# A change to a kernel

A Trainium2 kernel in raw Bass. Each change is traced through the code before it is run; then its result is given, and at the end why.

## The inputs

From the reference program:

~~~python
D_MODEL = 1024
BATCH = 1
SEQ = 128
DEPTH = 1
DEC_BATCH = 1
DEC_SEQ = 512
PAST_LEN = 128
GRID_W = 64
N_HEADS_M = 8
HEAD_DIM_M = 128
D_MLSTM = N_HEADS_M * HEAD_DIM_M
CHUNK = 64
POOL_WINDOWS = (2, 4, 8, 16)
N_POOL_GROUPS = 4
POOL_GROUP_DIM = 128
D_POOL = N_POOL_GROUPS * POOL_GROUP_DIM
N_EXPERT_GROUPS = 4
EXPERTS_PER_GROUP = 4
N_EXPERTS = N_EXPERT_GROUPS * EXPERTS_PER_GROUP
D_EXPERT = 512
TOP_K_IN_GROUP = 2
IN_SPLITS = (D_MLSTM, D_MLSTM, D_MLSTM, D_MLSTM, 4 * N_HEADS_M, D_POOL, D_MODEL, D_MODEL)
D_IN = 4 * D_MLSTM + 4 * N_HEADS_M + D_POOL + 2 * D_MODEL
GATE_OFFSET = 4 * D_MLSTM
EPS = 1e-6
NEG = -1e30
kernel_name = "hybrid_mlstm_pool_hiermoe_diffusion_step"
~~~

The reference program's inputs, by name, type and shape:

~~~text
x_prompt: float32 [1, 128, 1024]
x_sample: float32 [1, 512, 1024]
state_C: float32 [1, 1, 2, 8, 128, 128]
state_n: float32 [1, 1, 2, 8, 128]
state_m: float32 [1, 1, 2, 8]
c: float32 [1, 1024]
c_ctx: float32 [1024]
w_mod: float32 [1, 1024, 6144]
b_mod: float32 [1, 6144]
g_norm1: float32 [1, 1024]
w_in: float32 [1, 1024, 6688]
b_in: float32 [1, 6688]
gn_gain: float32 [1, 1024]
w_pool_grp: float32 [1, 4, 128, 128]
pool_scale: float32 [1, 512]
w_proj_a: float32 [1, 1024, 1024]
w_proj_b: float32 [1, 512, 1024]
w_out: float32 [1, 1024, 1024]
g_norm2: float32 [1, 1024]
w_router_grp: float32 [1, 1024, 4]
b_router_grp: float32 [1, 4]
w_router_exp: float32 [1, 1024, 4, 4]
b_router_exp: float32 [1, 4, 4]
w_exp_gate: float32 [1, 16, 1024, 512]
w_exp_up: float32 [1, 16, 1024, 512]
w_exp_down: float32 [1, 16, 512, 1024]
g_final: float32 [1024]
~~~

## The kernel

This version passes the check below. Parts that the changes do not touch are left out, as marked.

~~~python
import concourse.bass as bass
from concourse import mybir
from contextlib import ExitStack
import numpy as np
F32 = mybir.dt.float32
F32R = mybir.dt.float32r
I32 = mybir.dt.int32
ALU = mybir.AluOpType
ACT = mybir.ActivationFunctionType
AX = mybir.AxisListType.X
P = 128
D = 1024
KT = D // P
TC, TL = 128, 512
T = TC + TL
NT = T // P
NL = TL // P
HALF = T // 2
H = 8
DH = 128
V1 = DH + 1
R16 = 2 * H
GP = 48
WIN = (2, 4, 8, 16)
NG = len(WIN)
GW, GR = 64, TL // 64
PAD = 8
CH = 2048
NRAW = 4
EG, EE = 4, 4
# ... lines 31 to 36 stand in the diff
ECH = 12
ERAW, ESPL = 4, 3
EPS = 1e-6
NEG = -1e30
SCALE = DH ** -0.5
N_MOD1 = 8
N_QK, N_V, N_U = 8, 4, 2
N_MOD2 = 16
N_O, N_G, N_B, N_A, N_OUT = 4, 8, 2, 4, 4
N_DENSE = N_MOD1 + N_QK + N_V + N_U + N_MOD2 + N_O + N_G + N_B + N_A + N_OUT
AT_QK = N_MOD1
AT_V = AT_QK + N_QK
# ... lines 49 to 55 left out
C_ID, C_ONE, C_FWD, C_BWD, C_STRICT, C_IOTA, C_NEGF, C_NEGB = (P * i for i in range(8))
# ... lines 57 to 62 left out
B_IN, B_MOD, G_1, G_2, G_F, G_N, P_S, W_END = 0, 52, 100, 108, 116, 124, 132, 136
class Steps:
    def __init__(self, eng, sem):
        self.eng, self.sem, self.base, self.n = eng, sem, 0, 0
    def on(self, ins):
        ins.then_inc(self.sem, 1)
        self.n += 1
    def wait(self):
        self.eng.wait_ge(self.sem, self.base + self.n)
    def do(self, ins):
        self.on(ins)
# ... lines 74 to 76 left out
def layer_kernel(nc, x_d, c_d, wst_d, wg_d, bg_d, col_d, wpool_d, wr_d, br_d, st_d, m0_d, cst_d,
                 rcnt_d, wexp_d, y_d, so_d, mo_d):
    ctx = ExitStack()
    with ctx:
# ... lines 81 to 84 left out
        def sem(name):
            return ctx.enter_context(nc.semaphore(name))
        cst = at("cst", 0, [P, C_END])
        ident, ones = cst[:, C_ID:C_ID + P], cst[:, C_ONE:C_ONE + P]
        iota = cst[:, C_IOTA:C_IOTA + P]
        eps = cst[:, C_EPS:C_EPS + 1]
        col = at("col", 4.25, [P, W_END])
        mod = at("mod", 4.875, [P, 48, 2])
        gain = at("gain", 5.25, [P, KT, 2])
# ... lines 94 to 115 left out
        hn = at("hn", 112, [P, KT, T])
        xT = at("xT", 132, [P, KT, T])
        rstd = at("rstd", 172.5, [P, T])
# ... lines 119 to 134 left out
        S = at("S", 51, [P, 20 * P])
# ... lines 136 to 150 left out
        CP = [at(f"CP{i}", TMP + 22.5 + 0.625 * i, [P, TC + 2 * PAD]) for i in range(2)]
# ... lines 152 to 156 left out
        xres = at("xres", 132, [P, KT, T])
        n2 = at("n2", 152, [P, KT, T])
        h2 = at("h2", 112, [P, KT, T])
        rs2 = at("rs2", 192.5, [P, T])
# ... lines 161 to 171 left out
        yh = at("yh", 96, [P, 2, D], F32R)
        yl = at("yl", 104, [P, 2, D], F32R)
        tkh = at("tkh", 152, [P, NT, D], F32R)
        tkl = at("tkl", 172, [P, NT, D], F32R)
# ... lines 176 to 184 left out
        t4 = at("t4", RT + 1.5, [P, NT, EE])
        t5 = at("t5", RT + 1.625, [P, NT, EE])
        t16 = at("t16", RT + 1.75, [P, NT, EG, EE])
        am = at("am", RT + 2.25, [P, NT + 1, NE])
        thr = at("thr", RT + 2.625, [P, 8])
        cum = at("cum", RT + 2.65625, [P, NT + 1, NE])
        lgT = at("lgT", 52, [EG + NE, T])
        yout = at("yout", 152, [P, KT, T])
        ps = ctx.enter_context(nc.psum_tensor("ps", [P, 8, 512], F32))
        def pair(e):
            return ps[:, 2 * (e % 4):2 * (e % 4) + 2, 0:HALF]
        def halves(ap):
# ... lines 197 to 204 stand in the diff
        blk_ready, blk_free = sem("blk_ready"), sem("blk_free")
        s_csil, s_sq, s_ssq, s_rstd, s_hn, s_hhi, s_hlo = (sem(n) for n in (
            "s_csil", "s_sq", "s_ssq", "s_rstd", "s_hn", "s_hhi", "s_hlo"))
        s_wgh, s_wgl, s_gps, s_gate, s_lsg, s_grow, s_gtok = (sem(n) for n in (
            "s_wgh", "s_wgl", "s_gps", "s_gate", "s_lsg", "s_grow", "s_gtok"))
        s_init, s_mrow, s_modT = sem("s_init"), sem("s_mrow"), sem("s_modT")
        s_pick, s_qst, s_kst, s_m, s_kw, s_sc, s_sev, s_tdg, s_exp, s_p, s_pv, s_nm = (
            sem(n) for n in ("s_pick", "s_qst", "s_kst", "s_m", "s_kw", "s_sc", "s_sev", "s_tdg",
                             "s_exp", "s_p", "s_pv", "s_nm"))
        m_free, qc5_free, qc1_free, pv6_free, pv7_free = (sem(n) for n in (
            "m_free", "qc5_free", "qc1_free", "pv6_free", "pv7_free"))
        s_o, s_hd, s_yh, s_yl = (sem(n) for n in ("s_o", "s_hd", "s_yh", "s_yl"))
        s_pool, s_ybh, s_mg, s_mgh, s_mgl, s_xr = (sem(n) for n in (
            "s_pool", "s_ybh", "s_mg", "s_mgh", "s_mgl", "s_xr"))
        s_sq2, s_ssq2, s_rs2, s_h2, s_lg, s_ex, s_am, s_rk, s_tkp, s_tk, s_tkl, s_cnt = (sem(n) for n in (
            "s_sq2", "s_ssq2", "s_rs2", "s_h2", "s_lg", "s_ex", "s_am", "s_rk", "s_tkp", "s_tk",
            "s_tkl", "s_cnt"))
        e_full = [sem(f"e_full{s}") for s in range(ERAW)]
        e_free = [sem(f"e_free{s}") for s in range(ERAW)]
        e_hi, e_mm = sem("e_hi"), sem("e_mm")
        e_th, e_act, e_sel, e_selp, e_selT, e_cmb, e_add, e_gat, e_aTp = (sem(n) for n in (
            "e_th", "e_act", "e_sel", "e_selp", "e_selT", "e_cmb", "e_add", "e_gat", "e_aTp"))
        e_xgh, e_xgl, e_aTh, e_aTl, e_yh, e_yl = (sem(n) for n in (
            "e_xgh", "e_xgl", "e_aTh", "e_aTl", "e_yh", "e_yl"))
        s_round = sem("s_round")
# ... lines 230 to 236 stand in the diff
        E_V, E_G8, E_U, E_O, E_Y, E_TH, E_PL, E_B, E_A, E_OUT, E_END = (
            16, 32, 33, 37, 45, 53, 69, 73, 81, 89, 97)
        CV, CU, CO, CTH, CB, CA, COUT = 8, 12, 14, 18, 26, 28, 32
        OFF_F, OFF_B = (0, 3 * P, 5 * P), (0, P, 3 * P)
        N_SMALL = 8
        HEAD_STEPS, PAIR_STEPS = 4, 18
        @block.sync
        def _(sp):
            smalls = [(cst[:, :], cst_d), (cin[:, :, :], c_d), (col[:, :], col_d),
                      (wgr[:, :, :], wg_d), (bg[:, :], bg_d), (m0[:, :], m0_d),
                      (wr[:, :, :], wr_d), (br[:, :], br_d)]
            assert len(smalls) == N_SMALL
            for dst, src in smalls:
                sp.dma_start(dst, src).then_inc(d_const, 16)
            for s in range(NRAW):
                sp.sem_inc(raw_free[s], 1)
            for s in range(ERAW):
                sp.sem_inc(e_free[s], 1)
# ... lines 255 to 265 stand in the diff
            for s in range(ERAW):
                if s == ERAW - 1:
                    sp.wait_ge(blk_ready, E_END)
                sp.dma_start(eraw[s][:, :], wexp_d[0, s, :, :]).then_inc(e_full[s], 16)
            sp.wait_ge(s_cnt, 1)
            rounds = sp.value_load(rounds_i[0:1, 0:1], min_val=1, max_val=ROUNDS)
            with sp.Fori(0, rounds) as r:
                with sp.Fori(0, NPAIR) as q:
                    n = r * NPAIR + q
                    for c in range(ERAW, ECH + ERAW):
# ... lines 276 to 283 stand in the diff
        @block.gpsimd
        def _(gp):
# ... lines 286 to 294 stand in the diff
                    gp.tensor_tensor(sq[:, 0, :], sq[:, 0, :], sq[:, k, :], ALU.add)\
                      .then_inc(done[1], 1)
            sum_squares(hn, (s_sq, s_sum1))
            gp.wait_ge(s_gtok, 1)
            gp.dma_start(stC[:, :, :, :], st_d).then_inc(d_st, 16)
            gp.wait_ge(blk_ready, E_O)
            def pick_rows(h):
                for d in range(2):
                    row = cst[0:R16, bass.ds(h + (C_ID + d * H), 1)]
                    gp.tensor_tensor(pick[d][:, :], ones[0:R16, :], row.broadcast_to([R16, P]),
                                     ALU.mult).then_inc(s_pick, 1)
            pick_rows(0)
            with gp.Fori(1, H) as h:
# ... lines 308 to 310 left out
            gp.dma_start(so_d, stC[:, :, :, :]).then_inc(s_sto, 16)
            gp.dma_start(mo_d, mlast[:, 2:3]).then_inc(s_sto, 16)
            gp.wait_ge(s_sto, 32)
            gp.dma_start(rcnt[:, :, :], rcnt_d).then_inc(d_pool, 16)
            gp.wait_ge(s_nm, H)
            gp.wait_ge(d_pool, 16)
            for g, w in enumerate(WIN):
                st.on(gp.memset(XP[0][:, :, :], 0.0))
                st.on(gp.memset(RP[0][:, :, :], 0.0))
                st.do(gp.memset(CP[0][:, :], 0.0))
                st.do(gp.tensor_copy(XP[0][:, :, PAD:PAD + GW],
                                     U[:, g, TC:T].rearrange("p (r c) -> p r c", c=GW)))
# ... lines 323 to 346 left out
                st.do(gp.tensor_tensor(mean_l, res, rcnt[:, g, TC:T].rearrange(
                    "p (r c) -> p r c", c=GW), ALU.mult))
                ul = U[:, g, TC:T].rearrange("p (r c) -> p r c", c=GW)
                st.do(gp.tensor_tensor(ul, mean_l, ul, ALU.subtract))
                st.do(gp.tensor_copy(CP[0][:, PAD:PAD + TC], U[:, g, 0:TC]))
                n, s, src = TC + 2 * PAD, 1, 0
# ... lines 353 to 357 left out
                cs = CP[src][:, PAD - w // 2:PAD - w // 2 + TC]
                st.do(gp.tensor_tensor(CP[1 - src][:, 0:TC], cs, rcnt[:, g, 0:TC], ALU.mult))
                st.do(gp.tensor_tensor(U[:, g, 0:TC], CP[1 - src][:, 0:TC], U[:, g, 0:TC],
                                       ALU.subtract))
            gp.dma_start(wpool[:, :, :], wpool_d).then_inc(d_wp, 16)
            gp.sem_inc(s_pool, 1)
            gp.wait_ge(s_mgl, KT)
            gp.dma_start(xres[:, :, :], x_d).then_inc(d_xr, 16)
            sum_squares(n2, (s_sq2, s_sum))
            gp.wait_ge(s_rs2, 1)
            for x in range(2):
# ... lines 369 to 375 stand in the diff
            st = Steps(act, a_steps)
# ... lines 377 to 401 stand in the diff
                           bias=bg[0:R16, :]).then_inc(s_gate, 1)
            act.activation(halves(gF[:, :]), ps[32:32 + R16, 6:8, 0:HALF], ACT.Identity,
                           bias=bg[32:32 + R16, :]).then_inc(s_gate, 1)
            act.wait_ge(s_lsg, 1)
            st.do(act.activation(gC[:, :], gC[:, :], ACT.Exp, scale=-1.0))
            act.activation(gC[:, :], gC[:, :], ACT.Ln, bias=cst[0:R16, C_ONE:C_ONE + 1])\
               .then_inc(s_gate, 1)
            with act.Fori(0, N_QK // NRAW) as i:
                for j in range(NRAW):
                    split_hi((j + 1) % NRAW, i + AT_QK // NRAW + (j + 1) // NRAW, (j + 1) % 2)
                    for b in range(2):
                        e = 2 * j + b
                        act.wait_ge(blk_ready, i * 8 + e + 1)
                        act.activation(halves(QK[:, i * 8 + e, :]), pair(e), ACT.Identity,
                                       bias=col[:, bass.ds(i * 8 + e + B_IN, 1)])\
                           .then_inc(blk_free, 1)
            def v_rows(v, e):
                act.wait_ge(blk_ready, e + 1)
                st.on(act.activation(Vt[:, 0:3, v, 0:DH], ps[:, 2 * (e % 4), 0:3 * P].rearrange(
# ... lines 421 to 424 left out
            for v in range(H):
                if v % 2 == 0:
                    c = AT_V + v // 2 + 1
                    split_hi(c % NRAW, c // NRAW, (v // 2 + 1) % 2)
                act.wait_ge(blk_ready, e + 1)
                act.activation(halves(vst[v % 2][:, :]), pair(e), ACT.Identity,
                               bias=col[:, 16 + v:17 + v]).then_inc(blk_free, 1)
# ... lines 432 to 439 left out
            st.on(act.activation(a_tok[:, :, :].rearrange("p t r -> p (t r)"), gps[:, 0:80], ACT.Copy))
            st.on(act.activation(wi_tok[:, 1:NT, :].rearrange("p t r -> p (t r)"), gps[:, 80:144],
                                 ACT.Exp))
            st.on(act.activation(em_tok[:, :, :].rearrange("p t r -> p (t r)"), gps[:, 144:224],
# ... lines 444 to 446 left out
            act.activation(ws_tok[:, :], ws_tok[:, :], ACT.Copy, scale=SCALE).then_inc(s_gtok, 1)
            for j in range(N_U):
                if j + 1 < N_U:
                    c = AT_U + j + 1
                    split_hi(c % NRAW, c // NRAW, (j + 1) % 2)
                for b in range(2):
                    e = E_U + 2 * j + b
                    act.wait_ge(blk_ready, e + 1)
                    act.activation(halves(U[:, 2 * j + b, :]), pair(e), ACT.Identity,
                                   bias=col[:, 24 + 2 * j + b:25 + 2 * j + b]).then_inc(blk_free, 1)
            act.wait_ge(s_gtok, 1)
            def scores_weights(i, hp, last=False):
                h, dg, off = i * 2 + hp, DG[hp], OFF[hp]
                def off_exp(d, j, o, t0, n):
                    act.activation(off[d][:, o:o + n], ps[:, 2 + d, t0:t0 + n], ACT.Exp,
                                   bias=a_tok[:, j + 1, bass.ds(h + d * H, 1)])
                def s_out(j):
# ... lines 464 to 466 left out
                    act.activation(S[:, o:o + n], ps[:, b, 0:n], ACT.Copy, scale=SCALE)\
# ... lines 468 to 480 left out
                for d in range(2):
                    act.activation(kw[hp][d][:, :], ps[:, 4, 2 * P:3 * P], ACT.Copy,
                                   scale=ws_tok[:, bass.ds(h + d * H, 1)]).then_inc(s_kw, 1)
# ... lines 484 to 500 left out
            with act.Fori(0, H // 2 - 1) as i:
# ... lines 502 to 512 left out
            split_hi(AT_O % NRAW, AT_O // NRAW, 0)
            final_state(i, 1)
            act.wait_ge(s_nm, H)
            for j in range(N_O):
                c = AT_O + j + 1
                split_hi(c % NRAW, c // NRAW, (j + 1) % 2)
                for b in range(2):
                    e, f = E_O + 2 * j + b, 2 * j + b
                    act.wait_ge(blk_ready, e + 1)
                    act.activation(halves(O[:, f, :]), pair(e), ACT.Tanh, scale=0.5,
                                   bias=col[:, 28 + f:29 + f]).then_inc(blk_free, 1)
                if j == 1:
                    act.wait_ge(s_hd, 1)
                    inv_rms(hss[:, :, :], hss[:, :, :], DH, s_o)
            act.wait_ge(blk_free, 4 + E_TH)
            with act.Fori(0, N_G // NRAW) as i:
                for j in range(NRAW):
                    c = AT_G + j + 1
                    split_hi(c % NRAW, i + c // NRAW, (j + 1) % 2)
                    for b in range(2):
                        f = 2 * j + b
                        act.wait_ge(blk_ready, i * 8 + E_TH + f + 1)
                        act.activation(halves(TH[:, i * 8 + f, :]), pair(E_TH + f), ACT.Tanh,
                                       scale=0.5, bias=col[:, bass.ds(i * 8 + 36 + f, 1)])\
                           .then_inc(blk_free, 1)
            for g in range(NG):
                act.wait_ge(blk_ready, E_PL + g + 1)
                act.activation(halves(ybh[:, g, :]), pair(E_PL + g), ACT.Copy,
                               scale=col[:, P_S + g:P_S + g + 1]).then_inc(s_ybh, 1)
            split_hi((AT_B + 1) % NRAW, (AT_B + 1) // NRAW, 1)
            for k in range(KT):
                act.activation(hhi[:, k, :], Y[:, k, :], ACT.Copy, scale=half_gn[:, k:k + 1])\
                   .then_inc(s_yh, 1)
            done = [E_B + 4, E_B + 8] + [E_A + 2 * j + 2 for j in range(6)]
            for j in range(N_A + N_OUT):
# ... lines 548 to 551 left out
                if j < 1 + N_A:
                    act.wait_ge(blk_ready, done[j])
                    split_hi(c % NRAW, c // NRAW, j % 2)
# ... lines 555 to 557 left out
                if j >= 1 + N_A:
                    act.wait_ge(blk_ready, done[j])
                    split_hi(c % NRAW, c // NRAW, j % 2)
            for k in range(KT):
                act.wait_ge(s_xr, k + 1)
                act.activation(n2[:, k, :], xres[:, k, :], ACT.Square).then_inc(s_sq2, 1)
            def expert_hi(c, n=0, used=True):
                act.wait_ge(e_full[c % ERAW], (n * (ECH // ERAW) + c // ERAW + 1) * 16)
                if used:
                    act.wait_ge(e_mm, n * ECH + c - ESPL + 1)
                act.activation(ehi[c % ESPL][:, :], eraw[c % ERAW][:, :], ACT.Copy)\
                   .then_inc(e_hi, 1)
# ... lines 570 to 580 stand in the diff
            def token_hi(t):
                act.wait_ge(s_tkp, t + 1)
                act.activation(tkh[:, t, :].rearrange("p (a n) -> p a n", a=2),
                               ps[:, 4 + 2 * (t % 2):6 + 2 * (t % 2), :], ACT.Copy)\
                   .then_inc(s_tk, 1)
            for t in range(2):
                token_hi(t)
            act.wait_ge(s_ex, 1)
            act.activation(t4[:, :, :], t4[:, :, :], ACT.Exp).then_inc(s_lg, 1)
            act.wait_ge(s_ex, 2)
            act.activation(r5[:, 4, :], r5[:, 4, :], ACT.Exp).then_inc(s_lg, 1)
            for t in range(2, NT):
# ... lines 593 to 599 left out
            def tanh_gate(x, n):
                act.wait_ge(e_mm, n * ECH + 4 * x + 4)
                act.activation(th[:, :], ps[:, 0, :], ACT.Tanh, scale=0.5).then_inc(e_th, 1)
# ... lines 603 to 606 left out
            def out_hi(x, n):
# ... lines 608 to 610 left out
                act.activation(yh[:, x, :].rearrange("p (a n) -> p a n", a=2), ps[:, 2:4, :],
                               ACT.Copy, scale=wslot[:, x:x + 1]).then_inc(e_yh, 1)
# ... lines 613 to 615 left out
            rounds = act.value_load(rounds_i[0:1, 0:1], min_val=1, max_val=ROUNDS)
            with act.Fori(0, rounds) as r:
                with act.Fori(0, NPAIR) as q:
                    n = r * NPAIR + q
# ... lines 620 to 631 left out
                    st_i.on(act.activation(flat[:, 0:1024].rearrange("p (a n) -> p a n", a=2),
                                           ps[:, 4:6, :], ACT.Copy))
                    st_i.on(act.activation(flat[:, 1024:2 * T], ps[:, 6, 0:2 * P], ACT.Copy))
# ... lines 635 to 644 left out
            for k in range(KT):
                act.wait_ge(e_add, rounds * (NPAIR * KT) + k + 1)
                act.activation(h2[:, k, :], xres[:, k, :], ACT.Square).then_inc(s_sqf, 1)
            act.wait_ge(s_ssf, 1)
            inv_rms(halves(rs2[:, :]), ps[:, 0:2, 0:HALF], D, s_rsf)
        @block.vector
        def _(dve):
# ... lines 652 to 660 left out
            dve.sem_inc(qc1_free, 1)
            dve.sem_inc(pv6_free, 1)
            dve.sem_inc(pv7_free, 1)
            dve.memset(csil[:, :, 0:2], 0.0).then_inc(s_csil, 1)
            dve.memset(csil[:, :, 4:6], 0.0).then_inc(s_csil, 1)
            dve.wait_ge(d_const, 16 * N_SMALL)
            dve.wait_ge(s_csil, 3)
            sl = csil[:, :, 2:4]
            st.do(dve.scalar_tensor_tensor(sl, sl, 1.0, cin[:, :, :], ALU.add, ALU.mult))
            dve.tensor_scalar(sl, sl, 0.5, None, ALU.mult).then_inc(s_csil, 1)
            st.on(dve.tensor_scalar(col[:, 28:52], col[:, 28:52], 0.5, None, ALU.mult))
            st.on(dve.tensor_scalar(half_gn[:, :], col[:, G_N:G_N + KT], 0.5, None, ALU.mult))
# ... lines 673 to 681 stand in the diff
                                    by(col[:, B_MOD:B_MOD + 16].unsqueeze(2), [P, 16, 2]), ALU.add))
# ... lines 683 to 703 stand in the diff
               .then_inc(s_lsg, 1)
            dve.wait_ge(s_gate, 3)
            st.wait()
            st.do(dve.tensor_tensor(gF[:, :], gB[:, :], gC[:, :], ALU.subtract))
            with dve.Fori(0, N_QK // NRAW) as i:
                for j in range(NRAW):
                    split_lo((j + 1) % NRAW, (j + 1) % 2, i * 4 + j + 1)
            split_lo((AT_V + 1) % NRAW, 1, CV + 1)
            mf, mb = cst[0:R16, C_MF:C_MF + 1], cst[0:R16, C_MB:C_MB + 1]
            segs = ((0, TC), (TC, T))
            def scans(dst_f, dst_b, src, initial, op):
                for (a, b), ini in zip(segs, initial):
                    st.on(dve.tensor_tensor_scan(dst_f[:, a:b], gOne[:, a:b], src[:, a:b], ini,
                                                 ALU.mult, op))
                    rev = slice(b - 1, a - 1 if a else None, -1)
                    st.on(dve.tensor_tensor_scan(dst_b[:, rev], gOne[:, rev], src[:, rev], ini,
                                                 ALU.mult, op))
                st.wait()
            def pick(dst, f, b):
                st.do(dve.tensor_scalar(f, f, mf, None, ALU.mult))
                st.do(dve.scalar_tensor_tensor(dst, b, mb, f, ALU.mult, ALU.add))
# ... lines 725 to 731 left out
            st.on(dve.tensor_scalar(negM[:, :], gB[:, :], -1.0, None, ALU.mult))
            st.on(dve.scalar_tensor_tensor(gC[:, :], gF[:, :], -1.0, gB[:, :], ALU.mult, ALU.subtract))
            for c, src in ((0, gB), (1, gF)):
                st.on(dve.tensor_scalar(mlast[:, 3:4], src[:, TC - 1:TC], mf, None, ALU.mult))
# ... lines 736 to 738 left out
            st.on(dve.tensor_tensor(mlast[:, 2:3], mlast[:, 0:1], mlast[:, 1:2], ALU.add))
            st.on(dve.tensor_scalar(gI[:, TC:T], negM[:, TC:T], m0[:, :], None, ALU.add))
            dve.tensor_scalar(gF[:, 0:TC], gA[:, 0:TC], mlast[:, 0:1], None, ALU.subtract)\
# ... lines 742 to 745 left out
            def exponents(i, hp):
                h = i * 2 + hp
                dve.wait_ge(s_m, h + 1)
                for d in range(2):
                    neg = cst[:, (C_NEGF, C_NEGB)[d]:(C_NEGF, C_NEGB)[d] + P]
                    for t in range(NT):
                        src = ps[:, 4, d * P:(d + 1) * P] if t == 0 else \
                            ps[:, 2 + d, (t - 1) * P:t * P]
                        ins = dve.scalar_tensor_tensor(
                            DG[hp][d][:, t, :], src, a_tok[:, t, bass.ds(h + d * H, 1)], neg,
                            ALU.add, ALU.min)
                    ins.then_inc(s_tdg, 1)
            def products(i, hp):
                h, dg, off = i * 2 + hp, DG[hp], OFF[hp]
                dve.wait_ge(s_sev, h * 5 + 5)
                for d in range(2):
# ... lines 762 to 765 left out
                    ins = dve.tensor_tensor(diag, diag, S[:, :].rearrange(
                        "p (j x) -> p j x", x=TL + P)[:, 0:NL, 0:P], ALU.mult)
                    if d == 1:
                        ins.then_inc(m_free, 1)
                    dve.tensor_tensor(dg[d][:, 0, :], dg[d][:, 0, :], S[:, 2048:2048 + P], ALU.mult)
                    for j in (range(0, 3), range(1, 4))[d]:
                        o = (OFF_F, OFF_B)[d][j - d]
                        t0, n = ((j + 1) * P, (3 - j) * P) if d == 0 else (0, j * P)
                        ins = dve.tensor_tensor(off[d][:, o:o + n], off[d][:, o:o + n],
                                                S[:, j * TL + t0:j * TL + t0 + n], ALU.mult)
                ins.then_inc(s_p, 1)
            def numerators(i, hp):
                h = i * 2 + hp
                dve.wait_ge(s_modT, h + 2)
                dve.tensor_tensor(mod[:, bass.ds(h * 4 + 16, 4), :],
                                  ps[:, 5, 0:8].rearrange("p (j c) -> p j c", c=2),
                                  by(col[:, bass.ds(h * 4 + B_MOD + 16, 4)].unsqueeze(2),
# ... lines 783 to 797 left out
            def outputs(i, hp, last=False):
# ... lines 799 to 815 left out
                if not last:
                    dve.tensor_copy(qst[:, :], QK[:, h + 1, TC:T]).then_inc(s_qst, 1)
                assert hs.n == HEAD_STEPS, hs.n
            dve.tensor_copy(qst[:, :], QK[:, 0, TC:T]).then_inc(s_qst, 1)
            exponents(0, 0)
            products(0, 0)
            with dve.Fori(0, H // 2 - 1) as i:
# ... lines 823 to 841 left out
            for t in range(NT):
                hv = Vt[:, t, :, 0:DH]
                st.do(dve.tensor_tensor(tmp, hv, hv, ALU.mult))
                ins = dve.tensor_reduce(hss[:, t, :], tmp, AX, ALU.add)
                if t < NT - 1:
                    st.do(ins)
                else:
                    ins.then_inc(s_hd, 1)
# ... lines 850 to 857 left out
            for k in range(KT):
# ... lines 859 to 861 left out
                st.on(dve.scalar_tensor_tensor(Y[:, k, 0:3 * P], O[:, k, 0:3 * P], 1.0,
# ... lines 863 to 866 left out
            with dve.Fori(0, N_G // NRAW) as i:
                for j in range(NRAW):
                    split_lo((AT_G + j + 1) % NRAW, (j + 1) % 2, i * 4 + CTH + j + 1)
            for g in range(NG):
                dve.wait_ge(s_ybh, g + 1)
                dve.scalar_tensor_tensor(halves(ybl[:, g, :]), pair(E_PL + g),
                                         col[:, P_S + g:P_S + g + 1], halves(f32(ybh[:, g, :])),
                                         ALU.mult, ALU.subtract).then_inc(blk_free, 1)
            split_lo((AT_B + 1) % NRAW, 1, CB + 1)
            for k in range(KT):
# ... lines 877 to 881 left out
                dve.scalar_tensor_tensor(halves(TH[:, k, :]), halves(TH[:, k, :]), 1.0, pair(e),
# ... lines 883 to 885 left out
            dve.tensor_scalar(half_gate[:, :, :], mod[:, 16:24, :], 0.5, None, ALU.mult)\
               .then_inc(v_steps, 1)
            st.n += 1
            for k in range(KT):
# ... lines 890 to 892 left out
                dve.scalar_tensor_tensor(halves(TH[:, KT + k, :]), halves(TH[:, KT + k, :]), 1.0,
# ... lines 894 to 907 left out
            dve.wait_ge(d_xr, 16)
            st.wait()
            for k in range(KT):
# ... lines 911 to 913 left out
                for j, (c, src, a, b) in enumerate(((0, pa[:, 0:TC], 0, TC),
                                                    (1, pa[:, TC:HALF], TC, HALF),
                                                    (1, pb[:, 0:HALF], HALF, T))):
                    st.on(dve.scalar_tensor_tensor(xres[:, k, a:b], src, half_gate[:, k, c:c + 1],
                                                   xres[:, k, a:b], ALU.mult, ALU.add))
# ... lines 919 to 929 left out
            st.do(dve.scalar_tensor_tensor(gain[:, :, :], mod[:, 32:40, :], 1.0,
                                           by(col[:, G_2:G_2 + KT].unsqueeze(2), [P, KT, 2]),
                                           ALU.add, ALU.mult))
            st.on(dve.memset(am[:, NT, :], 0.0))
            st.on(dve.memset(cum[:, 0, :], 0.0))
            dve.wait_ge(s_rs2, 1)
            for k in range(KT):
                dve.tensor_tensor(h2[:, k, :], xres[:, k, :], rs2[:, :], ALU.mult).then_inc(s_hn2, 1)
# ... lines 938 to 980 left out
            st.on(dve.tensor_tensor(t5[:, :, :], o1[:, :, :], o2[:, :, :], ALU.add))
# ... lines 982 to 996 left out
            st.on(dve.tensor_tensor(o1[:, :, :], o1[:, :, :], over(wa, EE), ALU.mult))
# ... lines 998 to 1024 left out
            def add_out(k, count, steps):
                dve.wait_ge(e_cmb, count)
                b = 2 + 2 * (k % 3)
                for c, src, a0, b0 in ((0, ps[:, b, 0:TC], 0, TC), (1, ps[:, b, TC:HALF], TC, HALF)):
                    steps.on(dve.scalar_tensor_tensor(xres[:, k, a0:b0], src,
                                                      mod[:, 40 + k, c:c + 1],
                                                      xres[:, k, a0:b0], ALU.mult, ALU.add))
                dve.scalar_tensor_tensor(xres[:, k, HALF:T], ps[:, b + 1, 0:HALF],
                                         mod[:, 40 + k, 1:2], xres[:, k, HALF:T],
                                         ALU.mult, ALU.add).then_inc(e_add, 1)
# ... lines 1035 to 1054 left out
            rounds = dve.value_load(rounds_i[0:1, 0:1], min_val=1, max_val=ROUNDS)
            with dve.Fori(0, rounds) as r:
                with dve.Fori(0, NPAIR) as q:
                    n = r * NPAIR + q
# ... lines 1059 to 1075 left out
                    out_lo(0, n)
                    act_lo(1, n)
                    expert_lo(12, n)
                    for a in range(2):
                        tokens_lo(a, n * 2 + 3 + a)
                    expert_lo(13, n)
                    expert_lo(14, n)
                    out_lo(1, n)
                    assert it.n == PAIR_STEPS, it.n
                dve.tensor_scalar(rank[:, :, :], rank[:, :, :], -float(SLOTS), None, ALU.add)\
                   .then_inc(s_round, 1)
# ... lines 1087 to 1096 stand in the diff
                return nc.tensor.matmul(out, lhsT, rhs, start=start, stop=stop)
            def three(groups, lh, ll, rh, rl, start, stop):
                for l, r, a, b in ((lh, rh, start, False), (lh, rl, False, False),
                                   (ll, rh, False, stop)):
                    for out, cut in groups:
                        last = mm(out, l, cut(r), a, b)
                return last
            def cut_half(a):
                return lambda r: r[:, a * HALF:(a + 1) * HALF]
            def block_out(e, wh, wl, kt, at_w, rh, rl, ready=None):
                groups = [(pair(e)[:, a, :], cut_half(a)) for a in range(2)]
                for k in range(kt):
# ... lines 1109 to 1122 left out
            def mod_chunk(slot, use, out, c2):
                pe.wait_ge(raw_full[slot], (use + 1) * 16)
                for k in range(KT):
                    last = mm(out, csil[:, k, 2 - 2 * c2:6 - 2 * c2],
                              raw[slot][:, k * 2 * P:(k + 1) * 2 * P],
                              k == 0 and c2 == 0, k == KT - 1 and c2 == 1)
                last.then_inc(raw_free[slot], 1)
            def square_sums(sq, summed, done):
                pe.wait_ge(summed, KT - 1)
                for a in range(2):
                    last = mm(ps[:, a, 0:HALF], ones, sq[:, 0, a * HALF:(a + 1) * HALF], True, True)
                last.then_inc(done, 1)
            pe.wait_ge(d_const, 16 * N_SMALL)
            pe.wait_ge(s_csil, 4)
            for c in range(N_MOD1):
# ... lines 1138 to 1145 stand in the diff
                                           ident[0:4, 0:4])
            last.then_inc(s_modT, 1)
            pe.wait_ge(s_wgl, 1)
            for k in range(KT):
                pe.wait_ge(s_hlo, k + 1)
                last = three([(ps[0:GP, 6 + a, 0:HALF], cut_half(a)) for a in range(2)],
                             wgh[:, k, :], wgl[:, k, :], hhi[:, k, :], hlo[:, k, :],
                             k == 0, k == KT - 1)
            last.then_inc(s_gps, 1)
            pe.wait_ge(s_gate, 2)
            with pe.Fori(0, N_QK // NRAW) as i:
                for j in range(NRAW):
                    dense(AT_QK + j, j % 2, 2 * j, i, per_i=8)
# ... lines 1159 to 1191 left out
            pe.wait_ge(d_st, 16)
            pe.wait_ge(s_init, 2)
            def scores(i, hp):
                h = i * 2 + hp
                first = isinstance(h, int) and h == 0
                pe.wait_ge(s_pick, h * 2 + 2)
                pe.wait_ge(m_free, h + 1)
                for d in range(2):
                    mm(ps[:, 2 + d, :], pick[d][:, :], negM[:, TC:T], True, True)
                for d in range(2):
                    mm(ps[:, 4, d * P:(d + 1) * P], pick[d][:, :], negM[:, 0:TC], True, True)
                pe.wait_ge(s_kst, h + 1)
                nc.tensor.transpose(ps[:, 4, 2 * P:3 * P], kst[:, 0:P], ident).then_inc(s_m, 1)
                if not first:
                    pe.wait_ge(s_mrow, h + 2)
                    pe.wait_ge(s_sev, h * 5)
                mm(ps[:, 0, 0:P], kst[:, 0:P], QK[:, h, 0:P], True, True).then_inc(s_sc, 1)
                if not first:
                    pe.wait_ge(qc1_free, h * 2 - 1)
                for j in range(NL):
                    if j:
                        pe.wait_ge(s_sev, h * 5 + j)
                    mm(ps[:, (j + 1) % 2, :], kst[:, (j + 1) * P:(j + 2) * P], QK[:, h, TC:T],
                       True, True).then_inc(s_sc, 1)
            def values(i, hp, last=False):
                h = i * 2 + hp
                def pv(t, bank, free):
                    pe.wait_ge(*free)
                    for d in range(2):
                        tiles = [t] if t == 0 else (range(1, t + 1), range(t, NT))[d]
                        for s in tiles:
# ... lines 1223 to 1230 left out
                            ins = mm(ps[:, bank, d * V1:(d + 1) * V1], w, Vt[:, s, h, :],
                                     s == tiles[0], s == tiles[-1])
                    ins.then_inc(s_pv, 1)
                pe.wait_ge(s_mrow, h + 3)
                pe.wait_ge(qc5_free, h * 3 + 1)
                for b in range(2):
                    ins = mm(ps[:, 5, 4 * b:4 * b + 4], mrow[:, b * P:(b + 1) * P], ident[0:4, 0:4],
                             True, True)
                ins.then_inc(s_modT, 1)
# ... lines 1240 to 1244 left out
                for t in range(NL):
# ... lines 1246 to 1249 left out
                    mm(ps[:, (5, 1)[t % 2], 0:2 * V1].rearrange("p (d n) -> p d n", n=V1),
# ... lines 1251 to 1256 left out
                for d in range(2):
                    ins = mm(ps[:, 7, d * V1:(d + 1) * V1], kw[hp][d][:, :], Vt[:, 0, h, :],
                             True, True)
                ins.then_inc(s_pv, 1)
# ... lines 1261 to 1267 left out
            with pe.Fori(0, H // 2 - 1) as i:
# ... lines 1269 to 1293 left out
            with pe.Fori(0, N_G // NRAW) as i:
# ... lines 1295 to 1297 left out
            pe.wait_ge(d_wp, 16)
            for g in range(NG):
                e = E_PL + g
                pe.wait_ge(blk_free, e + 1)
                for a in range(2):
                    last = mm(pair(e)[:, a, :], wpool[:, g, :], U[:, g, a * HALF:(a + 1) * HALF],
# ... lines 1304 to 1315 left out
            square_sums(n2, s_sum, s_ssq2)
            for k in range(KT):
                pe.wait_ge(s_h2, k + 1)
                for a in range(2):
                    last = mm(ps[0:EG + NE, 2 + a, 0:HALF], wr[:, k, :],
                              h2[:, k, a * HALF:(a + 1) * HALF], k == 0, k == KT - 1)
            last.then_inc(s_lgp, 1)
            def token_major(t):
                if t >= 2:
                    pe.wait_ge(s_tkl, t - 1)
                for k in range(KT):
                    last = nc.tensor.transpose(ps[:, 4 + 2 * (t % 2) + k // 4, (k % 4) * P:
                                                  (k % 4 + 1) * P], h2[:, k, t * P:(t + 1) * P], ident)
# ... lines 1329 to 1341 left out
            mm(out, cst[:, C_STRICT:C_STRICT + P], am[:, :, :], True, False)
            mm(out, ones, cum[:, :, :], False, True).then_inc(s_rk, 1)
            for t in range(4, NT):
                token_major(t)
            def gather():
                for k in range(KT):
                    out = ps[:, 4 + k // 2, (k % 2) * 2 * SLOTS:(k % 2 + 1) * 2 * SLOTS]
                    for t in range(NT):
                        for src in (tkh, tkl):
                            last = mm(out, src[:, t, k * P:(k + 1) * P], sel[:, t, :],
# ... lines 1352 to 1354 left out
            def combine(adds, k):
                if k >= 3:
                    pe.wait_ge(e_add, adds + k - 2)
                b = 2 + 2 * (k % 3)
                parts = [(x, src) for x in range(2) for src in (yh, yl)]
                for x, src in parts:
                    for a in range(2):
                        last = mm(ps[:, b + a, 0:HALF], src[:, x, k * P:(k + 1) * P],
                                  selT[:, x, a * HALF:(a + 1) * HALF],
# ... lines 1364 to 1405 left out
            rounds = pe.value_load(rounds_i[0:1, 0:1], min_val=1, max_val=ROUNDS)
            with pe.Fori(0, rounds) as r:
                with pe.Fori(0, NPAIR) as q:
                    n = r * NPAIR + q
# ... lines 1410 to 1418 left out
                    pe.wait_ge(e_add, n * KT + KT)
                    for x in range(2):
# ... lines 1421 to 1424 left out
                        for t in range(NT):
                            last = mm(ps[:, 7, x:x + 1], f32(sel[:, t, x * SLOTS:(x + 1) * SLOTS]),
                                      wtok[:, t, bass.ds(q * 2 + x, 1)], t == 0, t == NT - 1)
                    last.then_inc(e_selp, 1)
                    down(0, n)
                    inner_T(1, n)
                    pe.wait_ge(e_sel, n + 2)
                    pe.wait_ge(e_selT, n + 2)
                    gather()
                    pe.wait_ge(e_aTl, n * 2 + 2)
                    pe.wait_ge(e_yl, n * 2 + 3)
                    down(1, n)
            pe.wait_ge(e_xgl, rounds * (NPAIR * 2) + 2)
# ... lines 1438 to 1444 stand in the diff
    c[:, C_ID:C_ID + P] = r == q
    c[:, C_ONE:C_ONE + P] = 1
    c[:, C_STRICT:C_STRICT + P] = r < q
    c[:, C_IOTA:C_IOTA + P] = q
    c[:, C_NEGF:C_NEGF + P] = np.where(r <= q, 0, NEG)
    c[:, C_NEGB:C_NEGB + P] = np.where(r >= q, 0, NEG)
    c[:H, C_MF] = 1
    c[H:R16, C_MB] = 1
    c[:, C_WT:C_WT + 4 * NT] = np.tile([8, 4, 2, 1], NT)
    c[:, C_THR:C_THR + ROUNDS] = np.arange(ROUNDS) * SLOTS
    c[:, C_EPS] = EPS
# ... lines 1456 to 1459 left out
    for g, w in enumerate(WIN):
        cnt[g, :TC] = width(TC, w)
        cnt[g, TC:] = np.outer(width(GR, w), width(GW, w)).ravel()
    return c, np.ascontiguousarray(np.broadcast_to(1 / cnt, (P, NG, T)), dtype=np.float32)
def _layout(i):
# ... lines 1465 to 1472 left out
    g0 = 4 * D
    pool, ga, gb = g0 + 4 * H, g0 + 4 * H + NG * P, g0 + 4 * H + NG * P + D
    qkvu = np.r_[0:3 * D, pool:pool + NG * P]
    late = np.r_[3 * D:4 * D, gb:gb + D, ga:ga + D]
    wm = i["w_mod"][0].reshape(KT, P, -1, 2, 2, P).transpose(2, 4, 1, 0, 3, 5).reshape(-1, P, CH)
    wst = np.concatenate([wm[:N_MOD1], chunks(w[:, qkvu], KT), wm[N_MOD1:], chunks(w[:, late], KT),
# ... lines 1479 to 1482 left out
    for dst, src in ((0, 0), (8, 16), (32, 8), (40, 24)):
        wg[:, :, dst:dst + H] = w[:, g0 + src:g0 + src + H].reshape(KT, P, H).transpose(1, 0, 2)
        bg[dst:dst + H, 0] = b[g0 + src:g0 + src + H]
    col = np.concatenate([cols(b[qkvu]), cols(b[late]), cols(i["b_mod"][0]), cols(i["g_norm1"][0]),
                          cols(i["g_norm2"][0]), cols(i["g_final"]), cols(i["gn_gain"][0]),
                          cols(i["pool_scale"][0])], axis=1)
    wr = np.concatenate([i["w_router_grp"][0], i["w_router_exp"][0].reshape(D, NE)], 1)
    br = np.concatenate([i["b_router_grp"][0], i["b_router_exp"][0].reshape(NE)])
    st = np.concatenate([i["state_C"][0, 0], i["state_n"][0, 0][..., None]], -1)
    up = lambda a: a.reshape(NPAIR, 2, 2, 4, P, DE).transpose(0, 1, 2, 4, 3, 5).reshape(
        NPAIR, 2, 2, P, CH)
    down = i["w_exp_down"][0].reshape(NPAIR, 4, 2, P, D).transpose(0, 1, 3, 2, 4).reshape(
        NPAIR, 4, P, CH)
    gu = np.stack([up(i["w_exp_gate"][0]), up(i["w_exp_up"][0])], 2).reshape(NPAIR, 8, P, CH)
    ex = np.concatenate([gu, down], 1)
    cst, rcnt = _constants()
    return dict(
        x=fm(np.concatenate([i["x_prompt"][0], i["x_sample"][0]])),
        c=fm(np.stack([i["c_ctx"], i["c"][0]])), wst=wst, wg=wg, bg=bg, col=col,
# ... lines 1502 to 1506 left out
def kernel(**inputs):
# ... lines 1508 to 1519 left out
    y = got["out_y"].transpose(2, 1, 0).reshape(T, D)
    so = got["out_so"].transpose(1, 2, 0, 3)
    return (np.ascontiguousarray(y[:TC])[None], np.ascontiguousarray(y[TC:])[None],
# ... lines 1523 to 1525 left out
~~~

## The check

Each version is built for the chip and then run in the instruction-level simulator with its race detector on. The run must end, and the outputs must be finite and agree with the reference within bounds. A version can fail by a data race, a semaphore race, a deadlock, NaN or inf, wrong values, a read of memory that it has not written, or a refusal by the build. The simulator fills memory that was never written with NaN and refuses most reads of bytes that still belong to an earlier tile.

## Change 1, to the kernel above

~~~diff
--- before.py
+++ after.py
@@ -31,6 +31,7 @@
 NE = EG * EE
 DE = 512
 FT = DE // P
+N_YD = 5
 SLOTS = 128
 ROUNDS = -(-T // SLOTS)
 NPAIR = NE // 2
@@ -197,8 +198,9 @@
             return ap.rearrange("p (a n) -> p a n", a=2)
         def f32(t):
             return t.bitcast(F32)
-        d_const, d_x, d_st, d_pool, d_wp, d_xr = (sem(n) for n in (
-            "d_const", "d_x", "d_st", "d_pool", "d_wp", "d_xr"))
+        d_const, d_st, d_pool, d_wp, d_xr = (sem(n) for n in (
+            "d_const", "d_st", "d_pool", "d_wp", "d_xr"))
+        d_x = [sem(f"d_x{k}") for k in range(KT)]
         raw_full = [sem(f"raw_full{s}") for s in range(NRAW)]
         raw_free = [sem(f"raw_free{s}") for s in range(NRAW)]
         hi_ready = sem("hi_ready")
@@ -230,7 +232,8 @@
         s_hn2, s_sum, s_lgp, s_lgT, s_sumf, s_sum1 = (sem(n) for n in (
             "s_hn2", "s_sum", "s_lgp", "s_lgT", "s_sumf", "s_sum1"))
         s_sqf, s_ssf, s_rsf, s_out = sem("s_sqf"), sem("s_ssf"), sem("s_rsf"), sem("s_out")
-        s_yo, s_sto = sem("s_yo"), sem("s_sto")
+        s_yo, s_yp, s_yg, s_sto, s_modded = (sem(n) for n in (
+            "s_yo", "s_yp", "s_yg", "s_sto", "s_modded"))
         a_steps, v_steps, g_steps = sem("act_steps"), sem("dve_steps"), sem("pool_steps")
         v_head, v_item, a_head = sem("dve_head_steps"), sem("dve_item_steps"), sem("act_loop_steps")
         block = ctx.enter_context(nc.Block())
@@ -255,11 +258,10 @@
             def load_raw(i, s):
                 sp.wait_ge(raw_free[s], i + 1)
                 sp.dma_start(raw[s][:, :], wst_d[i * NRAW + s, :, :]).then_inc(raw_full[s], 16)
-            for s in range(NRAW):
-                if s == 2:
-                    sp.dma_start(xT[:, :, :], x_d).then_inc(d_x, 16)
-                load_raw(0, s)
-            with sp.Fori(1, N_DENSE // NRAW) as i:
+            for c in range(N_MOD1):
+                load_raw(c // NRAW, c % NRAW)
+                sp.dma_start(xT[:, c, :], x_d[:, c, :]).then_inc(d_x[c], 16)
+            with sp.Fori(N_MOD1 // NRAW, N_DENSE // NRAW) as i:
                 for s in range(NRAW):
                     load_raw(i, s)
             sp.wait_ge(blk_ready, E_OUT)
@@ -276,8 +278,13 @@
                         sp.wait_ge(e_free[c % ERAW], n * (ECH // ERAW) + c // ERAW + 1)
                         sp.dma_start(eraw[c % ERAW][:, :], wexp_d[q + c // ECH, c % ECH, :, :])\
                           .then_inc(e_full[c % ERAW], 16)
-            for k in range(KT):
-                sp.wait_ge(s_yo, k + 1)
+            first, last = list(range(N_YD)), list(range(N_YD, KT))
+            order = sorted(first + last, key=lambda k: k * 3 if k < N_YD else (k - N_YD) * 5 + 4)
+            for k in order:
+                if k < N_YD:
+                    sp.wait_ge(s_yo, k + 1)
+                else:
+                    sp.wait_ge(s_yp, k - N_YD + 1)
                 sp.dma_start(y_d[:, k, :], yout[:, k, :]).then_inc(s_out, 16)
             sp.wait_ge(s_out, 16 * KT)
             sp.wait_ge(s_sto, 32)
@@ -286,9 +293,9 @@
             st = Steps(gp, g_steps)
             gp.memset(gOne[:, :], 1.0).then_inc(s_init, 1)
             gp.memset(Vt[:, :, :, DH:V1], 1.0).then_inc(s_init, 1)
-            def sum_squares(sq, done):
+            def sum_squares(sq, done, n=KT):
                 gp.wait_ge(done[0], 1)
-                for k in range(1, KT):
+                for k in range(1, n):
                     gp.wait_ge(done[0], k + 1)
                     if k > 1:
                         gp.wait_ge(done[1], k - 1)
@@ -369,7 +376,12 @@
                 gp.memset(f32(yh[:, x, :]), 0.0).then_inc(e_yh, 1)
                 gp.memset(f32(yl[:, x, :]), 0.0).then_inc(e_yl, 1)
             gp.memset(f32(selT[:, :, :]), 0.0).then_inc(e_selT, 1)
-            sum_squares(h2, (s_sqf, s_sumf))
+            sum_squares(h2, (s_sqf, s_sumf), KT // 2)
+            gp.wait_ge(s_yg, KT)
+            gp.wait_ge(s_rsf, 1)
+            for k in range(N_YD, KT):
+                gp.tensor_tensor(yout[:, k, :], yout[:, k, :], rs2[:, :], ALU.mult)\
+                  .then_inc(s_yp, 1)
         @block.scalar
         def _(act):
             act.sem_inc(blk_free, 4)
@@ -377,25 +389,32 @@
             def split_hi(slot, use, p):
                 act.wait_ge(raw_full[slot], (use + 1) * 16)
                 act.activation(whi[p][:, :], raw[slot][:, :], ACT.Copy).then_inc(hi_ready, 1)
+            def modulate(x, k, shift, normed, done):
+                act.wait_ge(normed, k + 1)
+                for c, a, b in ((0, 0, TC), (1, TC, T)):
+                    ins = act.activation(x[:, k, a:b], x[:, k, a:b], ACT.Identity,
+                                         bias=mod[:, shift + k, c:c + 1], scale=gain[:, k, c:c + 1])
+                ins.then_inc(done, 1)
             def inv_rms(out, in_, n, sem_):
                 st.do(act.activation(out, in_, ACT.Ln, bias=eps, scale=1.0 / n))
                 act.activation(out, out, ACT.Exp, scale=-0.5).then_inc(sem_, 1)
             act.wait_ge(d_const, 16 * N_SMALL)
             act.activation(csil[:, :, 2:4], cin[:, :, :], ACT.Tanh, scale=0.5).then_inc(s_csil, 1)
             act.activation(wgh[:, :, :], wgr[:, :, :], ACT.Copy).then_inc(s_wgh, 1)
-            act.wait_ge(d_x, 16)
             for k in range(KT):
+                act.wait_ge(d_x[k], 16)
                 act.activation(hn[:, k, :], xT[:, k, :], ACT.Square).then_inc(s_sq, 1)
-            act.wait_ge(s_ssq, 1)
-            inv_rms(halves(rstd[:, :]), ps[:, 0:2, 0:HALF], D, s_rstd)
             for b in range(2):
-                if b:
-                    split_hi(AT_QK % NRAW, AT_QK // NRAW, 0)
                 act.wait_ge(raw_free[NRAW - 1], b + 2)
                 act.activation(mrow1[:, b * 512:(b + 1) * 512], ps[0:4, 2 + b, :], ACT.Copy)\
                    .then_inc(s_mrow, 1)
+                if b == 0:
+                    split_hi(AT_QK % NRAW, AT_QK // NRAW, 0)
+            act.wait_ge(s_ssq, 1)
+            inv_rms(halves(rstd[:, :]), ps[:, 0:2, 0:HALF], D, s_rstd)
             for k in range(KT):
-                act.wait_ge(s_hn, k + 1)
+                modulate(hn, k, 0, s_hn, s_modded)
+                act.wait_ge(s_modded, k + 1)
                 act.activation(hhi[:, k, :], hn[:, k, :], ACT.Copy).then_inc(s_hhi, 1)
             act.wait_ge(s_gps, 1)
             act.activation(halves(gI[:, :]), ps[0:R16, 6:8, 0:HALF], ACT.Identity,
@@ -570,11 +589,7 @@
             act.wait_ge(s_ssq2, 1)
             inv_rms(halves(rs2[:, :]), ps[:, 0:2, 0:HALF], D, s_rs2)
             for k in range(KT):
-                act.wait_ge(s_hn2, k + 1)
-                for c, a, b in ((0, 0, TC), (1, TC, T)):
-                    ins = act.activation(h2[:, k, a:b], h2[:, k, a:b], ACT.Identity,
-                                         bias=mod[:, 24 + k, c:c + 1], scale=gain[:, k, c:c + 1])
-                ins.then_inc(s_h2, 1)
+                modulate(h2, k, 24, s_hn2, s_h2)
             act.wait_ge(s_lgp, 1)
             act.activation(halves(lgT[:, :]), ps[0:EG + NE, 2:4, 0:HALF], ACT.Copy)\
                .then_inc(s_lgT, 1)
@@ -673,9 +688,6 @@
             dve.wait_ge(s_wgh, 1)
             dve.tensor_tensor(wgl[:, :, :], wgr[:, :, :], f32(wgh[:, :, :]), ALU.subtract)\
                .then_inc(s_wgl, 1)
-            dve.wait_ge(s_rstd, 1)
-            for k in range(KT):
-                st.on(dve.tensor_tensor(hn[:, k, :], xT[:, k, :], rstd[:, :], ALU.mult))
             split_lo(AT_QK % NRAW, 0, 0)
             dve.wait_ge(s_modT, 1)
             st.do(dve.tensor_tensor(mod[:, 0:16, :], ps[:, 4, 0:32].rearrange("p (j c) -> p j c", c=2),
@@ -683,21 +695,17 @@
             st.do(dve.scalar_tensor_tensor(gain[:, :, :], mod[:, 8:16, :], 1.0,
                                            by(col[:, G_1:G_1 + KT].unsqueeze(2), [P, KT, 2]),
                                            ALU.add, ALU.mult))
-            def modulate(dst, src, k, shift):
-                return [dve.tensor_scalar(dst[:, k, a:b], src[:, k, a:b], gain[:, k, c:c + 1],
-                                          mod[:, shift + k, c:c + 1], ALU.mult, ALU.add)
-                        for c, a, b in ((0, 0, TC), (1, TC, T))]
             def input_lo(k):
                 dve.wait_ge(s_hhi, k + 1)
                 dve.tensor_tensor(hlo[:, k, :], hn[:, k, :], f32(hhi[:, k, :]), ALU.subtract)\
                    .then_inc(s_hlo, 1)
-            for k in range(KT):
-                ctx_part, lat_part = modulate(hn, hn, k, 0)
-                st.on(ctx_part)
-                lat_part.then_inc(s_hn, 1)
-                if k:
-                    input_lo(k - 1)
-            input_lo(KT - 1)
+            dve.wait_ge(s_rstd, 1)
+            for k in range(KT + 2):
+                if k < KT:
+                    dve.tensor_tensor(hn[:, k, :], xT[:, k, :], rstd[:, :], ALU.mult)\
+                       .then_inc(s_hn, 1)
+                if k >= 2:
+                    input_lo(k - 2)
             dve.wait_ge(s_gate, 2)
             st.on(dve.tensor_scalar(gB[:, :], gF[:, :], 0.0, None, ALU.min))
             dve.scalar_tensor_tensor(gC[:, :], gF[:, :], -1.0, gF[:, :], ALU.mult, ALU.max)\
@@ -1087,10 +1095,15 @@
                 dve.wait_ge(s_round, r + 1)
             for k in range(KT):
                 add_out(k, rounds * (NPAIR * KT) + k + 1, st)
+            dve.wait_ge(e_add, rounds * (NPAIR * KT) + KT)
+            for k in range(KT):
+                dve.tensor_scalar(yout[:, k, :], xres[:, k, :], col[:, G_F + k:G_F + k + 1], None,
+                                  ALU.mult).then_inc(s_yg, 1)
+            dve.wait_ge(s_yg, KT)
             dve.wait_ge(s_rsf, 1)
-            for k in range(KT):
-                dve.scalar_tensor_tensor(yout[:, k, :], xres[:, k, :], col[:, G_F + k:G_F + k + 1],
-                                         rs2[:, :], ALU.mult, ALU.mult).then_inc(s_yo, 1)
+            for k in range(N_YD):
+                dve.tensor_tensor(yout[:, k, :], yout[:, k, :], rs2[:, :], ALU.mult)\
+                   .then_inc(s_yo, 1)
         @block.tensor
         def _(pe):
             def mm(out, lhsT, rhs, start, stop):
@@ -1138,8 +1151,7 @@
                 q = c // 2
                 mod_chunk(c % NRAW, c // NRAW, ps[0:4, 2 + q // 2, (q % 2) * 2 * P:
                                                   (q % 2 + 1) * 2 * P], c % 2)
-                if c == N_MOD1 // 2 - 1:
-                    square_sums(hn, s_sum1, s_ssq)
+            square_sums(hn, s_sum1, s_ssq)
             for b in range(8):
                 pe.wait_ge(s_mrow, b // 4 + 1)
                 last = nc.tensor.transpose(ps[:, 4, 4 * b:4 * b + 4], mrow1[:, b * P:(b + 1) * P],
@@ -1438,7 +1450,15 @@
             outputs_split(rounds * NPAIR)
             for k in range(KT):
                 combine(rounds * (NPAIR * KT), k)
-            square_sums(h2, s_sumf, s_ssf)
+            for k in [*range(KT // 2, KT), 0]:
+                if k:
+                    pe.wait_ge(s_sqf, k + 1)
+                else:
+                    pe.wait_ge(s_sumf, KT // 2 - 1)
+                for a in range(2):
+                    last = mm(ps[:, a, 0:HALF], ones, h2[:, k, a * HALF:(a + 1) * HALF],
+                              k == KT // 2, k == 0)
+            last.then_inc(s_ssf, 1)
 def _constants():
     c = np.zeros((P, C_END), np.float32)
     r, q = np.arange(P)[:, None], np.arange(P)[None, :]
~~~

### Trace

1. The hunks, in order.
- `N_YD = 5` is a constant for splitting the output.
- `d_x` becomes eight semaphores `d_x[k]`.
- New semaphores are `s_yp`, `s_yg` and `s_modded`.
- SP: the first two raw rounds are unrolled, with an x slice after each chunk; the loop now starts at 2.
- SP tail: stores of `yout` in a mixed order, on `s_yo` or `s_yp`.
- Pool: `sum_squares` gains `n`; the last call uses 4; Pool multiplies `yout[5..7]` by `rs2`.
- ACT: `modulate` now serves `hn` and `h2`; per-slice `d_x` waits; `mrow1` copies and the first `split_hi` move ahead of `inv_rms`.
- DVE: `hn = xT*rstd` moves after `gain`, increments `s_hn`, and is interleaved with `input_lo`.
- DVE tail: `yout = xres*g`, then a multiply by `rs2` for k<5.
- PE: `square_sums(hn)` moves after chunk 7; the final sum is accumulated over h2[4..7] and h2[0], banks 0 and 1.

2. SP start: can the interleaving lock up? c=0..3 call `load_raw(0, s)`, waiting for `raw_free[s] >= 1`, met by `sp.sem_inc(raw_free[s], 1)`. c=4 waits for `raw_free[0] >= 2`, which PE's `mod_chunk(0, 0, ...)` gives. That needs only `raw_full[0] >= 16`, `d_const` and `s_csil >= 4`, none dependent on x. c=7 waits for `raw_free[3] >= 2`, chunk 3's increment. The loop starts at 8//4 = 2 and first waits for `raw_free[0] >= 3`, from chunk 4. Chunk indices 0..7 then 8.. are covered once each. Each x slice is `[P, 640]` on both sides and has its own semaphore, so 16 means that slice has landed.

3. ACT, first part. Eight squares each wait for `d_x[k] >= 16`. For b=0 it waits for `raw_free[3] >= 2`: chunks 0..3 wrote bank 2 and are complete. Then `split_hi(0, 2, 0)` waits for `raw_full[0] >= 48`, which follows PE's chunk 4. PE reaches chunk 4 without ACT beyond `s_csil`. For b=1, `raw_free[3] >= 3` is chunk 7, bank 3. Bank 2 is read while PE may write bank 3, which are different banks.

4. Does the moved `square_sums` form a cycle? PE waits for `s_sum1 >= 7`; Pool gives it from `s_sq` 1..8, and ACT gives those before anything that waits for PE's result. PE then writes banks 0 and 1 and increments `s_ssq`; ACT's `inv_rms` waits for it. The eight transposes wait for `s_mrow` 1 and 2, given before `inv_rms`. DVE waits in turn for `hi_ready` (`split_lo`), `s_modT` and `s_rstd`. Every edge points forward.

5. DVE/ACT ping-pong on `hn`. Is overwriting the squares safe? `s_rstd` follows `s_ssq`, which follows `s_sum1 >= 7`, so Pool's reads of hn[1..7] and PE's read of hn[0] are done. At k=0 and 1 DVE only writes, giving `s_hn` = 1, 2. At k=2 it writes hn[2], then waits for `s_hhi >= 1`: ACT needs only `s_hn >= 1`. At k=5 it writes hn[5] and waits for `s_hhi >= 4`, needing `s_hn >= 4`. At k=8 and 9 only `input_lo(6)` and `input_lo(7)` run. No wait is for something issued later.

6. Are `gain` and `mod` complete when ACT reads them as scale and bias? DVE's `st.do` lines for both precede the first `hn` multiply. The tail of `do` is in omitted lines 74 to 76; if it waits, as the mod-to-gain dependency already requires, both have landed before `s_hn` rises. Operands are `[P, 1]` scale and bias; the Trainium skill's ScalarE page allows per-partition pointers for both.

7. `modulate` increments only after the second activation. `act.wait_ge(s_modded, k + 1)` covers that half by its own completion. The first half was issued earlier on an engine whose queue the Trainium skill's TensorE page calls strict FIFO, so that completion covers it too. DVE's `hlo` read follows `s_hhi`.

8. Aliasing question: formerly all xT reads were issued before any `hhi` write; now hhi[0] and hlo[0] are written while xT[3..7] is still to be read. xT spans 132 to 152 KiB and hn 112 to 132. The `hhi` and `hlo` addresses are in omitted lines 94 to 115, so no overlap can be shown. They must outlive hn through the dense projections that read them. This remains the largest unseen point in the first half. rstd at 172.5 is still read only after `s_rstd`. `mrow1` was already written concurrently with DVE's rstd and xT reads in the old order, so its earlier place brings no visible overlap.

9. Later banks. The gate projection uses banks 6 and 7, and dense block 0 uses 0 and 1 after `s_gate >= 2`, which ACT raises after its rstd read of those banks. Gain's later rewrite follows ACT's reads by a long chain.

10. Final squares. ACT writes h2[k] after `e_add` and gives `s_sqf` k+1. Pool adds k=1..3 into h2[0], giving `s_sumf` = 3. PE order is 4, 5, 6, 7, 0: k=4 waits for `s_sqf >= 5` and starts banks 0 and 1; k=5..7 accumulate; k=0 waits for `s_sumf >= 3`, with stop set. The sum is h2[4]+..+h2[7] plus the folded h2[0..3], each slice once. Each half has its own bank, so the two starts clear separate zero regions.

11. Could banks 0 or 1 still have a reader when PE starts earlier than before? `s_sqf >= 5` means ACT has passed its expert work, and it rests on five final `e_add` increments by DVE, issued after DVE's expert reads. Final combines use b = 2, 4, 6, so banks 2..7 belong to `add_out`, with no conflict against 0 and 1.

12. `yout` at 152..172 lies over `tkh` (152..172). It is now written at `e_add >= rounds*64 + 8`, earlier than after `s_rsf`. The readers of `tkh` include PE's `gather`, issued before the last combines. TensorE matmuls complete in program order, and `add_out` waits for `e_cmb`, so all those reads are done. The wait value is reachable: prologue-free rounds give 64 each, plus 8 from the last `add_out` loop. xres is only read by DVE and ACT together.

13. Split of the last multiply. DVE waits for `s_yg >= 8` and `s_rsf >= 1`, then does 0..4 (`s_yo` to 5). Pool waits for the same pair and does 5..7 (`s_yp` to 3). The slices are disjoint, all in SBUF, and a multiply is legal on Pool. Pool's earlier work needs no `s_yg`, and DVE needs nothing more from Pool than `s_sumf`, already given; no cycle.

14. Stores. Sort keys are 0, 3, 6, 9, 12 for k=0..4 and 4, 9, 14 for k=5..7: order 0, 1, 5, 2, 3, 6, 4, 7. Waits are `s_yo` k+1, and `s_yp` 1, 2, 3. `s_out >= 128` counts all eight. The value is xres*g*rs2, the same product.

15. Leftovers. DVE's `modulate` is removed and its only printed caller goes with it. `v_steps` counts follow `st.n`, so dropping the `st.on` calls stays consistent. Ten more semaphores leave the printed total under the 256 on the core, of which some are reserved.

16. Weighing: no fault was found in the printed lines. The riskiest new access is the early write of `yout` over `tkh`, closed by `dve.wait_ge(e_add, rounds * (NPAIR * KT) + KT)`. The interleaved hhi writes against xT depend on unseen addresses, a modest remaining risk of a race. The forecast is that the version passes.

Verdict before the run: it passes the check (chance of passing: 86 in 100).

### Result

The version passed the check.

## Why change 1 passed

A near version failed with a semaphore race:

~~~text
SemaphoreRace: Activation (I-633) waits for semaphore $101 d_x >= 16, which can be met by SP (I-197) (incremented it to 16) and also by SP (I-206) (incremented it to 64): on hardware the wait may pass after either.
~~~

From that version to this one:

~~~diff
--- before.py
+++ after.py
@@ -199,6 +199,7 @@
         def f32(t):
             return t.bitcast(F32)
-        d_const, d_x, d_st, d_pool, d_wp, d_xr = (sem(n) for n in (
-            "d_const", "d_x", "d_st", "d_pool", "d_wp", "d_xr"))
+        d_const, d_st, d_pool, d_wp, d_xr = (sem(n) for n in (
+            "d_const", "d_st", "d_pool", "d_wp", "d_xr"))
+        d_x = [sem(f"d_x{k}") for k in range(KT)]
         raw_full = [sem(f"raw_full{s}") for s in range(NRAW)]
         raw_free = [sem(f"raw_free{s}") for s in range(NRAW)]
@@ -260,5 +261,5 @@
             for c in range(N_MOD1):
                 load_raw(c // NRAW, c % NRAW)
-                sp.dma_start(xT[:, c, :], x_d[:, c, :]).then_inc(d_x, 16)
+                sp.dma_start(xT[:, c, :], x_d[:, c, :]).then_inc(d_x[c], 16)
             with sp.Fori(N_MOD1 // NRAW, N_DENSE // NRAW) as i:
                 for s in range(NRAW):
@@ -402,5 +403,5 @@
             act.activation(wgh[:, :, :], wgr[:, :, :], ACT.Copy).then_inc(s_wgh, 1)
             for k in range(KT):
-                act.wait_ge(d_x, 16 * (k + 1))
+                act.wait_ge(d_x[k], 16)
                 act.activation(hn[:, k, :], xT[:, k, :], ACT.Square).then_inc(s_sq, 1)
             for b in range(2):
@@ -1095,4 +1096,5 @@
             for k in range(KT):
                 add_out(k, rounds * (NPAIR * KT) + k + 1, st)
+            dve.wait_ge(e_add, rounds * (NPAIR * KT) + KT)
             for k in range(KT):
                 dve.tensor_scalar(yout[:, k, :], xres[:, k, :], col[:, G_F + k:G_F + k + 1], None,
~~~

The easiest place to break is the x load, now eight DMAs instead of one. SP issues each `xT[:, c, :]` slice without waiting for the one before, so several are in flight together. The DMA page of the Trainium skill states that each engine posts its own +1, and that two DMAs in flight on one semaphore can fill each other's count. The code prevents this with `.then_inc(d_x[c], 16)` and `act.wait_ge(d_x[k], 16)`: each semaphore has a single producer, and 16 can only mean that slice.

The near version used `.then_inc(d_x, 16)` and `act.wait_ge(d_x, 16 * (k + 1))`. The message shows the wait for 16 met by I-197 (count 16) and also by I-206 (count 64); I-206 is likely the fourth x slice. ACT could square a slice that had not landed.

The near version also lacked `dve.wait_ge(e_add, rounds * (NPAIR * KT) + KT)`. DVE writes `xres` in `add_out` and the next DVE loop reads it. The Vector page says the DRAIN does not make a same-engine read-after-write safe, but it measured stale data only with no instruction between, and one intervening DVE op removed it. Here other DVE ops stand between each slice's write and its read, so the wait makes the order explicit, and nothing shown says that the values would be wrong without it. Its absence alone was not run: the message names only `d_x`.

On a chip. No chip run of this version is shown, and a pass in the simulator leaves that open.

The trace in hindsight. Step 2 decided it: "each x slice ... has its own semaphore, so 16 means that slice has landed".

Step 16 is false in saying the write of `yout` over `tkh` is "closed by" the `e_add` wait. That overlap is already closed by `dve.wait_ge(e_cmb, count)` in `add_out`, as step 12 itself argues; the `e_add` wait orders DVE's reads of `xres` behind its own writes, a hazard no step raised.

Steps 6 and 8 rested on left-out lines: the body of `do` and the `hhi`/`hlo` addresses. The pass settles both for the simulator only.

To carry over. When one DMA is split into several that are in flight together, check that the count of each wait that guards one slice can be filled only by that slice, as with one semaphore per slice; a wait for the total of all of them may share one. When a new DVE loop reads what the preceding DVE loop wrote, look for a completion wait between them.
